# Attention mask accumulated into the score banks by the tensor engine, with exponentials read from PSUM, and a reordered start-up

A Trainium2 kernel in raw Bass, reviewed for correctness before it was run.

## The reference

~~~python
import math
import numpy as np
import jax
import jax.numpy as jnp
from jax import lax
D_MODEL = 1024
BATCH = 1
SEQ = 256
DEPTH = 2
HEAD_DIM = 64
DIL_PAIRS = ((128, 1), (512, 4), (2048, 16))
N_DIL_GROUPS = len(DIL_PAIRS)
HEADS_PER_DIL_GROUP = 4
N_HEADS_A = N_DIL_GROUPS * HEADS_PER_DIL_GROUP
N_HEADS_B = 8
MOBA_BLOCK = 256
MOBA_TOPK = 3
MOBA_Q_CHUNK = 32
ROPE_THETA = 500000.0
ROT_DIM = HEAD_DIM // 4
D_FF = 4 * D_MODEL
CONV_WIDTH = 3
RMS_EPS = 1e-6
WIDTH_A = N_HEADS_A * HEAD_DIM
WIDTH_A_OUT = HEADS_PER_DIL_GROUP * HEAD_DIM
WIDTH_B = N_HEADS_B * HEAD_DIM
SPLIT_SIZES = (WIDTH_A, WIDTH_A, WIDTH_A, WIDTH_B, WIDTH_B, WIDTH_B, D_MODEL, D_MODEL)
D_IN = sum(SPLIT_SIZES)
kernel_name = "hybrid_dilated_moba_gated_convffn"
def rmsnorm(x, g):
    xf = x.astype(jnp.float32)
    y = xf * lax.rsqrt(jnp.mean(xf * xf, axis=-1, keepdims=True) + RMS_EPS)
    return (y * g.astype(jnp.float32)).astype(x.dtype)
def partial_rope(t, positions):
    half = ROT_DIM // 2
    inv_freq = ROPE_THETA ** (-jnp.arange(0, ROT_DIM, 2, dtype=jnp.float32) / ROT_DIM)
    ang = positions.astype(jnp.float32)[:, None, :, None] * inv_freq
    cos = jnp.cos(ang).astype(t.dtype)
    sin = jnp.sin(ang).astype(t.dtype)
    x1 = t[..., :half]
    x2 = t[..., half:ROT_DIM]
    return jnp.concatenate([x1 * cos - x2 * sin, x2 * cos + x1 * sin, t[..., ROT_DIM:]], axis=-1)
def dilated_group_attention(q, k, v, window, dilation):
    B, H, S, Dh = q.shape
    L = S // dilation
    w = window // dilation
    nb = -(-L // w)
    Lp = nb * w
    def to_sub(t):
        t = t.reshape(B, H, L, dilation, Dh).transpose(0, 1, 3, 2, 4)
        t = jnp.pad(t, ((0, 0), (0, 0), (0, 0), (0, Lp - L), (0, 0)))
        return t.reshape(B, H, dilation, nb, w, Dh)
    qb, kb, vb = to_sub(q), to_sub(k), to_sub(v)
    def with_prev(t):
        prev = jnp.concatenate([jnp.zeros_like(t[:, :, :, :1]), t[:, :, :, :-1]], axis=3)
        return jnp.concatenate([prev, t], axis=4)
    k2, v2 = with_prev(kb), with_prev(vb)
    scores = jnp.einsum('bhrnqd,bhrnkd->bhrnqk', qb, k2).astype(jnp.float32) * (Dh ** -0.5)
    qi = jnp.arange(w)[:, None]
    kj = jnp.arange(2 * w)[None, :]
    dist = w + qi - kj
    band = (dist >= 0) & (dist <= w)
    blk = jnp.arange(nb)[:, None, None]
    valid = band[None] & ((blk > 0) | (kj[None] >= w))
    scores = jnp.where(valid, scores, -jnp.inf)
    lse = jax.nn.logsumexp(scores, axis=-1)
    p = jnp.exp(scores - lse[..., None])
    out = jnp.einsum('bhrnqk,bhrnkd->bhrnqd', p.astype(v.dtype), v2)
    out = out.reshape(B, H, dilation, Lp, Dh)[:, :, :, :L].transpose(0, 1, 3, 2, 4).reshape(B, H, S, Dh)
    lse = lse.reshape(B, H, dilation, Lp)[..., :L].transpose(0, 1, 3, 2).reshape(B, H, S)
    return out, lse
def dilated_mixture_attention(qa, ka, va):
    outs, lses = [], []
    for g, (window, dilation) in enumerate(DIL_PAIRS):
        sl = slice(g * HEADS_PER_DIL_GROUP, (g + 1) * HEADS_PER_DIL_GROUP)
        o, l = dilated_group_attention(qa[:, sl], ka[:, sl], va[:, sl], window, dilation)
        outs.append(o)
        lses.append(l)
    outs = jnp.stack(outs, axis=0)
    alpha = jax.nn.softmax(jnp.stack(lses, axis=0), axis=0)
    return jnp.sum(alpha[..., None].astype(outs.dtype) * outs, axis=0)
def moba_attention(q, k, v):
    B, H, S, Dh = q.shape
    nblk = -(-S // MOBA_BLOCK)
    Sp = nblk * MOBA_BLOCK
    pad = ((0, 0), (0, 0), (0, Sp - S), (0, 0))
    q, k, v = jnp.pad(q, pad), jnp.pad(k, pad), jnp.pad(v, pad)
    kb = k.reshape(B, H, nblk, MOBA_BLOCK, Dh)
    vb = v.reshape(B, H, nblk, MOBA_BLOCK, Dh)
    k_mean = jnp.mean(kb.astype(jnp.float32), axis=3)
    n_chunks = Sp // MOBA_Q_CHUNK
    chunks_per_block = MOBA_BLOCK // MOBA_Q_CHUNK
    k_eff = min(MOBA_TOPK, nblk)
    scale = Dh ** -0.5
    qc = q.reshape(B, H, n_chunks, MOBA_Q_CHUNK, Dh).transpose(2, 0, 1, 3, 4)
    bi = jnp.arange(B)[:, None, None, None]
    hi = jnp.arange(H)[None, :, None, None]
    def one_chunk(args):
        c, q_c = args
        blk = c // chunks_per_block
        gate = jnp.einsum('bhqd,bhnd->bhqn', q_c.astype(jnp.float32), k_mean)
        past = jnp.arange(nblk) < blk
        gate = jnp.where(past, gate, -jnp.inf)
        top_val, top_idx = lax.top_k(gate, k_eff)
        sel_valid = jnp.isfinite(top_val)
        k_sel = kb[bi, hi, top_idx]
        v_sel = vb[bi, hi, top_idx].reshape(B, H, MOBA_Q_CHUNK, k_eff * MOBA_BLOCK, Dh)
        qs = q_c * scale
        s_sel = jnp.einsum('bhqd,bhqjkd->bhqjk', qs, k_sel).astype(jnp.float32)
        s_sel = jnp.where(sel_valid[..., None], s_sel, -jnp.inf).reshape(B, H, MOBA_Q_CHUNK, k_eff * MOBA_BLOCK)
        k_own = lax.dynamic_index_in_dim(kb, blk, axis=2, keepdims=False)
        v_own = lax.dynamic_index_in_dim(vb, blk, axis=2, keepdims=False)
        s_own = jnp.einsum('bhqd,bhkd->bhqk', qs, k_own).astype(jnp.float32)
        q_pos = (c % chunks_per_block) * MOBA_Q_CHUNK + jnp.arange(MOBA_Q_CHUNK)
        causal = jnp.arange(MOBA_BLOCK)[None, :] <= q_pos[:, None]
        s_own = jnp.where(causal, s_own, -jnp.inf)
        p = jax.nn.softmax(jnp.concatenate([s_sel, s_own], axis=-1), axis=-1).astype(v.dtype)
        n_sel = k_eff * MOBA_BLOCK
        return (jnp.einsum('bhqk,bhqkd->bhqd', p[..., :n_sel], v_sel)
                + jnp.einsum('bhqk,bhkd->bhqd', p[..., n_sel:], v_own))
    outs = lax.map(one_chunk, (jnp.arange(n_chunks), qc))
    return outs.transpose(1, 2, 0, 3, 4).reshape(B, H, Sp, Dh)[:, :, :S]
def conv_ffn(h, w_up, conv_w, conv_b, w_down):
    S = h.shape[1]
    u = h @ w_up
    up = jnp.pad(u, ((0, 0), (CONV_WIDTH - 1, 0), (0, 0)))
    u = sum(up[:, j:j + S, :] * conv_w[j] for j in range(CONV_WIDTH)) + conv_b
    gate, val = jnp.split(u, 2, axis=-1)
    return (jax.nn.gelu(gate, approximate=True) * val) @ w_down
def setup_inputs(seed: int = 0) -> dict:
    key = jax.random.key(seed)
    ks = jax.random.split(key, 20)
    f32 = jnp.float32
    def nrm(k, shape, fan_in):
        return jax.random.normal(k, shape, f32) * (fan_in ** -0.5)
    def gain(k):
        return 1.0 + 0.02 * jax.random.normal(k, (DEPTH, D_MODEL), f32)
    x = jax.random.normal(ks[0], (BATCH, SEQ, D_MODEL), f32)
    offsets = jax.random.randint(ks[1], (BATCH,), 0, 4096, dtype=jnp.int32)
    positions = offsets[:, None] + jnp.arange(SEQ, dtype=jnp.int32)[None, :]
    return {
        "x": x,
        "positions": positions,
        "norm_pre_mix": gain(ks[2]),
        "w_in": nrm(ks[3], (DEPTH, D_MODEL, D_IN), D_MODEL),
        "b_gate": 0.01 * jax.random.normal(ks[4], (DEPTH, 2 * D_MODEL), f32),
        "w_proj_a": nrm(ks[5], (DEPTH, WIDTH_A_OUT, D_MODEL), WIDTH_A_OUT),
        "w_proj_b": nrm(ks[6], (DEPTH, WIDTH_B, D_MODEL), WIDTH_B),
        "w_out": nrm(ks[7], (DEPTH, D_MODEL, D_MODEL), D_MODEL),
        "norm_post_mix": gain(ks[8]),
        "norm_pre_ffn": gain(ks[9]),
        "w_up": nrm(ks[10], (DEPTH, D_MODEL, 2 * D_FF), D_MODEL),
        "conv_w": nrm(ks[11], (DEPTH, CONV_WIDTH, 2 * D_FF), CONV_WIDTH),
        "conv_b": 0.01 * jax.random.normal(ks[12], (DEPTH, 2 * D_FF), f32),
        "w_down": nrm(ks[13], (DEPTH, D_FF, D_MODEL), D_FF),
        "norm_post_ffn": gain(ks[14]),
    }
def reference(x, positions, norm_pre_mix, w_in, b_gate, w_proj_a, w_proj_b, w_out, norm_post_mix,
              norm_pre_ffn, w_up, conv_w, conv_b, w_down, norm_post_ffn):
    B, S, _ = x.shape
    split_idx = np.cumsum(SPLIT_SIZES)[:-1].tolist()
    def heads(t, n_heads):
        return t.reshape(B, S, n_heads, HEAD_DIM).transpose(0, 2, 1, 3)
    def merge_heads(t):
        return t.transpose(0, 2, 1, 3).reshape(B, S, -1)
    for l in range(DEPTH):
        h = rmsnorm(x, norm_pre_mix[l])
        proj = h @ w_in[l]
        qa, ka, va, qb, kb, vb, ga, gb = jnp.split(proj, split_idx, axis=-1)
        qa = partial_rope(heads(qa, N_HEADS_A), positions)
        ka = partial_rope(heads(ka, N_HEADS_A), positions)
        qb = partial_rope(heads(qb, N_HEADS_B), positions)
        kb = partial_rope(heads(kb, N_HEADS_B), positions)
        ya = merge_heads(dilated_mixture_attention(qa, ka, heads(va, N_HEADS_A)))
        yb = merge_heads(moba_attention(qb, kb, heads(vb, N_HEADS_B)))
        gate_a = jax.nn.sigmoid(ga + b_gate[l, :D_MODEL])
        gate_b = jax.nn.sigmoid(gb + b_gate[l, D_MODEL:])
        merged = gate_a * (ya @ w_proj_a[l]) + gate_b * (yb @ w_proj_b[l])
        x = x + rmsnorm(merged @ w_out[l], norm_post_mix[l])
        h = rmsnorm(x, norm_pre_ffn[l])
        x = x + rmsnorm(conv_ffn(h, w_up[l], conv_w[l], conv_b[l], w_down[l]), norm_post_ffn[l])
    return x
_drawn_inputs = setup_inputs
def setup_inputs(seed=0):
    import zlib
    import numpy as np
    out = dict(_drawn_inputs(seed))
    spreads = {}
    factors = {'b_gate': 8.0, 'conv_b': 4.574, 'norm_post_ffn': 3.515}
    for name, (base, spread) in spreads.items():
        noise = np.random.default_rng([zlib.crc32(name.encode()), seed]).standard_normal(out[name].shape)
        drawn = base * np.exp(spread * noise) if base else spread * noise
        out[name] = jnp.asarray(drawn.astype(out[name].dtype))
    for name, factor in factors.items():
        out[name] = (out[name] * factor).astype(out[name].dtype)
    return out
~~~

## The kernel before

This version passed the check below.

Parts that the change does not touch are left out, as marked.

~~~python
import math
from contextlib import ExitStack
import numpy as np
import concourse.bass as bass
from concourse import mybir
F32 = mybir.dt.float32
F32R = mybir.dt.float32r
BF16 = mybir.dt.bfloat16
I32 = mybir.dt.int32
ALU = mybir.AluOpType
ACT = mybir.ActivationFunctionType
AX_X = mybir.AxisListType.X
P = 128
SEQ = 256
TT = SEQ // P
D = 1024
KD = D // P
DEPTH = 2
HD = 64
HEADS_A, HEADS_B, GROUP = 12, 8, 4
NGRP_A = HEADS_A // GROUP
NGRP = (HEADS_A + HEADS_B) // GROUP
HEADS = HEADS_A + HEADS_B
GW = GROUP * HD
WIDTH_A, WIDTH_B = HEADS_A * HD, HEADS_B * HD
GATE_COL = 3 * WIDTH_A + 3 * WIDTH_B
DFF = 4 * D
NCH = DFF // P
HALF_ROT = 8
THETA = 500000.0
EPS = 1e-6
SCALE = HD ** -0.5
WINDOWS = ((128, 1), (512, 4), (2048, 16))
MASKED = -1e30
TILE = 2048
RING = 3
NTILE = 78
T_GATE, T_PA, T_PB, T_OUT, T_FFN = 15, 23, 24, 26, 30
Y = GW + WIDTH_B
KY = Y // P
C_CONV, C_CONVB, C_BGATE = 0, 192, 256
PROWS = (96, 96, 80)
NPRM = sum(PROWS)
STRIDE_STEPS = 7
MASK_STEPS = 1 + 2 + 2
ANGLE_STEPS = 1 + 1 + 2 + 3 + 1
TABLE_STEPS = ANGLE_STEPS + 2
MIX_BEFORE_EXP = 3
MIX_STEPS = 13
START_FILL, LAYER_FILL, FFN_FILL = 10, 16, 12
def build_trunk(nc, x, positions, norm_pre_mix, w_in, b_gate, w_proj_a, w_proj_b, w_out, norm_post_mix,
                norm_pre_ffn, w_up, conv_w, conv_b, w_down, norm_post_ffn, out):
    ctx = ExitStack()
    def sb(name, shape, dt=F32):
        return ctx.enter_context(nc.sbuf_tensor(name, shape, dt))
    def sem(name):
        return ctx.enter_context(nc.semaphore(name))
    w_raw = sb("w_raw", [P, RING, TILE])
    w_hi = sb("w_hi", [P, RING, TILE], F32R)
    w_lo = sb("w_lo", [P, RING, TILE], F32R)
    xs = sb("xs", [P, TT, D])
    junk = sb("junk", [P, TT, D], BF16)
    wide = sb("wide", [P, HEADS * TT * HD])
    hn = wide[:, 0:TT * D].rearrange("p (t d) -> p t d", t=TT)
    o_all = wide[:]
    hT_hi = sb("hT_hi", [P, KD, SEQ], F32R)
    hT_lo = sb("hT_lo", [P, KD, SEQ], F32R)
    g_pre = sb("g_pre", [P, 2, D])
    g_post = sb("g_post", [P, 2, D])
    half_x, half_acc = sb("half_x", [P, 2, TT, 2]), sb("half_acc", [P, 2, TT, 2])
    mean_x, mean_acc = sb("mean_x", [P, 2, TT]), sb("mean_acc", [P, 2, TT])
    rstd_x, rstd_acc = sb("rstd_x", [P, 2, TT]), sb("rstd_acc", [P, 2, TT])
    table_probe = sb("table_probe", [P, 1])
    minus_half = sb("minus_half", [P, 1])
    qkv = sb("qkv", [P, TT, 3, GW])
    rope_t = sb("rope_t", [P, 4, TT, 2 * GROUP, HALF_ROT])
    qkT = sb("qkT", [P, 2, 2 * SEQ])
    masked = sb("masked", [P, 2, 3 * P])
    probs = sb("probs", [P, 2, 3 * P])
    probsT = sb("probsT", [P, 2, 3 * P])
    mx = sb("mx", [P, GROUP, TT])
    nb = sb("nb", [P, GROUP, TT])
    den = sb("den", [P, GROUP, TT])
    nb_all = sb("nb_all", [P, HEADS * TT])
    den_all = sb("den_all", [P, HEADS * TT])
    mix_e = sb("mix_e", [P, HEADS_A * TT])
    mix_t = sb("mix_t", [P, 6, GROUP * TT])
    coef = sb("coef", [P, HEADS * TT])
    y = sb("y", [P, TT, Y])
    yT_hi = sb("yT_hi", [P, KY, SEQ], F32R)
    yT_lo = sb("yT_lo", [P, KY, SEQ], F32R)
    gates = sb("gates", [P, 2 * KD, SEQ])
    ag = gates[:, 0:KD, :].rearrange("p k n -> p (k n)").rearrange("p (t d) -> p t d", t=TT)
    conv = sb("conv", [P, 2, 2 * SEQ])
    prod = sb("prod", [P, 2, SEQ])
    act_hi = sb("act_hi", [P, 2, SEQ], F32R)
    act_lo = sb("act_lo", [P, 2, SEQ], F32R)
    ident = sb("ident", [P, P])
    ident_b = sb("ident_b", [P, P], BF16)
    mask = sb("mask", [P, NGRP, 3 * P], BF16)
    dist = sb("dist", [P, 3 * P], I32)
    dist_m = sb("dist_m", [P, 3 * P], I32)
    prm_rows = sb("prm_rows", [PROWS[0], 3, P])
# ... lines 104 to 112 left out
    ps = ctx.enter_context(nc.psum_tensor("ps", [P, 8, 512], F32))
    B_S, B_PT, B_T, B_O, B_ACC = 3, 5, 6, 7, 4
# ... lines 115 to 119 left out
    pos_landed = sem("pos_landed")
    gpre_landed = [sem(f"gpre_landed{s}") for s in range(2)]
    gpost_landed = sem("gpost_landed")
    ident_made = sem("ident_made")
    dist_made = sem("dist_made")
    stride_made = sem("stride_made")
    mask_step = sem("mask_step")
    prm_tr = sem("prm_tr")
    prm_made = sem("prm_made")
    bgate_made = sem("bgate_made")
    table_step = sem("table_step")
    sin_made = sem("sin_made")
    tables_loaded = sem("tables_loaded")
    x_ready = [sem(f"x_ready{t}") for t in range(TT)]
    acc_sq = sem("acc_sq")
    ag_made = sem("ag_made")
    acc_mean = sem("acc_mean")
    acc_rstd = sem("acc_rstd")
    x_sq = sem("x_sq")
    x_mean = sem("x_mean")
    x_rstd = sem("x_rstd")
    h_ready = sem("h_ready")
    h_tr = sem("h_tr")
    hT_hi_made = sem("hT_hi_made")
    hT_lo_made = sem("hT_lo_made")
    proj_ev = sem("proj_ev")
    rope_step = sem("rope_step")
    rope_done = sem("rope_done")
    qk_tr = sem("qk_tr")
    qk_ev = sem("qk_ev")
    scores_done = sem("scores_done")
    masked_made = sem("masked_made")
    mx_made = sem("mx_made")
    nb_made = sem("nb_made")
    exp_done = sem("exp_done")
    pt_done = sem("pt_done")
    pt_ev = sem("pt_ev")
    pv_done = sem("pv_done")
    o_ev = sem("o_ev")
    mix_step = sem("mix_step")
    mix_exp = sem("mix_exp")
    y_tr = sem("y_tr")
    yT_hi_made = sem("yT_hi_made")
    yT_lo_made = sem("yT_lo_made")
# ... lines 164 to 188 left out
    def wait_x(eng, l, s, t, b):
        if s == 0:
            eng.wait_ge(x_ready[t], l * 4 + 16)
        else:
            eng.wait_ge(x_ready[t], l * 4 + (16 + b + 1))
    def wait_acc(eng, l, s, t):
        if t == 0:
# ... lines 196 to 200 left out
    def branch_bank(v):
        return (v + B_ACC) % 8
    def head_count(l, a, h):
        return l * HEADS + a * GROUP + h + 1
    block = ctx.enter_context(nc.Block())
    @block.sync
    def _(sp):
        sp.dma_start(pos_i[:], positions.rearrange("o (t p) -> p (o t)", p=P),
                     allow_slow_non_contiguous=True).then_inc(pos_landed, 16)
        sp.dma_start(xs[:, 0, :], x[0, 0:P, :]).then_inc(x_ready[0], 16)
        def load(l, j, i, halves):
            sp.wait_ge(lo_made, nth(l, j, i) + 1)
# ... lines 213 to 230 left out
        def gain(l, to, g, landed):
            sp.dma_start(to, g[bass.ds(l, 1), :].to_broadcast([P, D])).then_inc(landed, 16)
        with sp.Fori(0, DEPTH) as l:
            gain(l, g_pre[:, 0, :], norm_pre_mix, gpre_landed[0])
# ... lines 235 to 264 left out
        for t in range(TT):
            sp.wait_ge(x_ready[t], 16 + 4 * DEPTH)
            sp.dma_start(out[0, t * P:(t + 1) * P, :], xs[:, t, :]).then_inc(stored, 16)
        sp.wait_ge(stored, 16 * TT)
    @block.gpsimd
    def _(pool):
        pool.memset(ident[:], 0.0).then_inc(mask_step, 1)
        pool.wait_ge(mask_step, 1)
        pool.affine_select(out=ident[:], in_=ident[:], pattern=[[-1, P]], compare_op=ALU.not_equal, fill=1.0,
                           base=0, channel_multiplier=1).then_inc(ident_made, 1)
        for f in range(HALF_ROT):
            pool.memset(freq[:, f:f + 1], float(np.float32(THETA ** (-f / HALF_ROT))))
        pool.iota(dist[:, 0:P], [[-1, P]], base=0, channel_multiplier=1)
        pool.iota(dist[:, P:3 * P], [[-1, 2 * P]], base=P, channel_multiplier=1).then_inc(dist_made, 1)
        pool.wait_ge(stride_made, STRIDE_STEPS)
        for lo, n, base in ((0, P, 0), (P, 2 * P, P)):
            m = mask[:, :, lo:lo + n]
            pool.affine_select(out=m, in_=m, pattern=[[0, NGRP], [-1, n]], compare_op=ALU.is_ge, fill=MASKED,
                               base=base, channel_multiplier=1).then_inc(mask_step, 1)
        for g, (window, _) in enumerate(WINDOWS):
            if window < SEQ:
                pool.wait_ge(mask_step, 3)
                for lo, n, base in ((0, P, 0), (P, 2 * P, P)):
                    m = mask[:, g, lo:lo + n]
                    pool.affine_select(out=m, in_=m, pattern=[[1, n]], compare_op=ALU.is_ge, fill=MASKED,
                                       base=window - base, channel_multiplier=-1).then_inc(mask_step, 1)
        pool.wait_ge(table_step, TABLE_STEPS)
        def root(l, s, t, mean, mean_made, rstd, rstd_made):
            pool.wait_ge(mean_made, tile_count(l, s, t))
            pool.tensor_tensor(rstd[:, s, t:t + 1], mean[:, s, t:t + 1], minus_half[:], ALU.pow).then_inc(rstd_made, 1)
        def root_acc(l, s, t):
            root(l, s, t, mean_acc, acc_mean, rstd_acc, acc_rstd)
        def root_x(l, s, t):
            root(l, s, t, mean_x, x_mean, rstd_x, x_rstd)
        pool.memset(minus_half[:], -0.5).then_inc(mask_step, 1)
        pool.wait_ge(mask_step, MASK_STEPS + 1)
        with pool.Fori(0, DEPTH) as l:
            for t in range(TT):
                root_x(l, 0, t)
            with pool.Fori(0, NGRP) as i:
                pool.wait_ge(proj_ev, l * 15 + i * 3 + 2)
                qk = qkv[:, :, 0:2, :].rearrange("p t c (h d) -> p t (c h) d", d=HD)
                x1, x2 = qk[:, :, :, 0:HALF_ROT], qk[:, :, :, HALF_ROT:2 * HALF_ROT]
# ... lines 308 to 310 left out
                last.then_inc(rope_step, 1)
                pool.wait_ge(rope_step, l * NGRP + i + 1)
                pool.tensor_tensor(x1, rope_t[:, 0], rope_t[:, 1], ALU.subtract)
                pool.tensor_tensor(x2, rope_t[:, 2], rope_t[:, 3], ALU.add).then_inc(rope_done, 1)
                pool.wait_ge(rope_done, l * NGRP + i + 1)
            for u in range(4):
                pool.wait_ge(mg_read, l * 8 + 5 + u)
                a, b = gates[:, 2 * u:2 * u + 2, :], gates[:, KD + 2 * u:KD + 2 * u + 2, :]
                pool.tensor_tensor(a, a, b, ALU.add).then_inc(mg_sum, 1)
            for t in range(TT):
                root_acc(l, 0, t)
                root_x(l, 1, t)
            def product(i, u, first):
                pool.wait_ge(gelu_done, l * NCH + i * 2 + u + 1)
                if not first:
                    pool.wait_ge(act_lo_made, l * NCH + i * 2 + u - 1)
                pool.tensor_tensor(prod[:, u, :], conv[:, u, 0:SEQ], conv[:, u, SEQ:2 * SEQ],
                                   ALU.mult).then_inc(prod_done, 1)
            product(0, 0, True)
            product(0, 1, True)
# ... lines 331 to 336 left out
    def _(act):
# ... lines 338 to 346 left out
        def square_x(l, s, t):
            mean_halves(l, s, t, lambda b: xs[:, t, half(b)], half_x, x_sq, lambda b: wait_x(act, l, s, t, b))
        def square_acc(l, s, t):
            def ready(b):
# ... lines 351 to 355 left out
        def norm_hi(l, s, t):
            for b in range(2):
                act.wait_ge(h_tr, half_count(l, s, t, b))
                act.activation(hT_hi[:, 4 * b:4 * b + 4, t * P:(t + 1) * P],
                               ps[:, B_ACC + 2 * t + b, :].rearrange("p (k n) -> p k n", k=4),
                               ACT.Copy).then_inc(hT_hi_made, 1)
        def evacuate(l, i, c, first):
            used(act, l, c, i)
            if not first and c == 0:
                act.wait_ge(qk_tr, l * 10 + i * 2)
            if not first and c == 2:
                act.wait_ge(pv_done, l * HEADS + i * GROUP)
            act.activation(qkv[:, :, c, :], ps[:, c, :].rearrange("p (t n) -> p t n", t=TT),
                           ACT.Copy).then_inc(proj_ev, 1)
        def gate_tanh(l, g):
            used(act, l, T_GATE + g)
            for v in range(2):
                blk = 2 * g + v
                last = act.activation(gates[:, blk, :], ps[:, g % 3, v * SEQ:(v + 1) * SEQ], ACT.Tanh, scale=0.5,
                                      bias=bgate2[:, blk:blk + 1])
            last.then_inc(gate_ev, 1)
        def exponentials(l, a, h, first):
            act.wait_ge(nb_made, head_count(l, a, h))
            if not first:
                act.wait_ge(pt_done, head_count(l, a, h - 2))
            e = h % 2
            for t, lo, hi in ((0, 0, P), (1, P, 3 * P)):
                last = act.activation(probs[:, e, lo:hi], masked[:, e, lo:hi], ACT.Exp,
                                      bias=nb[:, h, t:t + 1], accum_out=den[:, h, t:t + 1])
            last.then_inc(exp_done, 1)
        def three_tiles(l, j, i, finish, attention, first=False):
            group = i - 1
            split_hi(l, j + 2, i)
            if attention:
                exponentials(l, group, 0, first)
                exponentials(l, group, 1, first)
            finish(0)
            if attention:
                exponentials(l, group, 2, False)
            split_hi(l, j + 3, i)
            if attention:
                exponentials(l, group, 3, False)
            finish(1)
            split_hi(l, j + 4, i)
            finish(2)
        act.wait_ge(table_step, ANGLE_STEPS)
        act.dma_start(xs[:, 1, :], x[0, P:2 * P, :]).then_inc(x_ready[1], 16)
        act.activation(sin[:], angle[:, 4], ACT.Sin)
        act.activation(angle[:, 5], angle[:, 4], ACT.Sin, scale=0.5).then_inc(sin_made, 1)
        def load_tables(n):
            act.wait_ge(tables_loaded, n)
            act.activation(table_probe[:], minus_half[:], ACT.Tanh).then_inc(tables_loaded, 1)
        act.wait_ge(mask_step, MASK_STEPS + 1)
        act.activation(table_probe[:], minus_half[:], ACT.Tanh).then_inc(tables_loaded, 1)
        with act.Fori(0, DEPTH) as l:
            for t in range(TT):
                square_x(l, 0, t)
                split_hi(l, t)
                norm_hi(l, 0, t)
            three_tiles(l, 0, 0, lambda c: evacuate(l, 0, c, True), False)
            act.wait_ge(prm_made, l + 1)
            act.mul(bgate2[:], prm[:, C_BGATE:C_BGATE + 2 * KD], 0.5).then_inc(bgate_made, 1)
            three_tiles(l, 0, 1, lambda c: evacuate(l, 1, c, False), True, first=True)
            with act.Fori(2, NGRP) as i:
                three_tiles(l, 0, i, lambda c: evacuate(l, i, c, False), True)
            act.wait_ge(bgate_made, l + 1)
            three_tiles(l, 0, NGRP, lambda c: gate_tanh(l, c), True)
            for g in range(3, 8):
                split_hi(l, T_GATE + g + 2)
                if g == 4:
                    act.wait_ge(mix_step, l * MIX_STEPS + MIX_BEFORE_EXP)
                    act.activation(mix_e[:], mix_e[:], ACT.Exp).then_inc(mix_exp, 1)
                gate_tanh(l, g)
                if g == 6:
                    for b in range(KY // 2):
                        act.wait_ge(y_tr, l * 3 + (b + 1))
                        act.activation(yT_hi[:, 2 * b:2 * b + 2, :], ps[:, B_S + b, :].rearrange(
                            "p (k n) -> p k n", k=2), ACT.Copy).then_inc(yT_hi_made, 1)
            split_hi(l, T_PB + 1)
            split_hi(l, T_OUT)
            for u in range(4):
# ... lines 437 to 439 left out
                act.activation(hT_hi[:, 2 * u:2 * u + 2, :], gates[:, 2 * u:2 * u + 2, :], ACT.Copy,
                               scale=0.5).then_inc(mg_hi, 1)
            for j in range(T_OUT + 2, T_FFN + 1):
                split_hi(l, j)
# ... lines 444 to 461 left out
            def gelu(i, u):
                act.wait_ge(conv_done, l * NCH + i * 2 + (u + 1))
                act.activation(conv[:, u, 0:SEQ], conv[:, u, 0:SEQ], ACT.Gelu_apprx_tanh).then_inc(gelu_done, 1)
            def round_act(i, u, to=act_hi):
                act.wait_ge(prod_done, l * NCH + i * 2 + (u + 1))
                act.activation(to[:, u, :], prod[:, u, :], ACT.Copy).then_inc(act_hi_made, 1)
            affine(T_FFN, 0, 0, 0, True)
            split_hi(l, T_FFN + 3)
            gelu(0, 0)
            affine(T_FFN + 1, 0, 0, 1, True)
            split_hi(l, T_FFN + 4)
            gelu(0, 1)
            def two_blocks(i, m, last):
# ... lines 475 to 478 left out
                gelu(i, 0)
                affine(T_FFN + 3, m, i, 1, False)
                if not last:
                    split_hi(l, T_FFN + 6, m)
                gelu(i, 1)
                if not last:
                    split_hi(l, T_FFN + 7, m)
            with act.Fori(1, NCH // 2 - 1) as i:
                two_blocks(i, i - 1, False)
            two_blocks(NCH // 2 - 1, NCH // 2 - 2, True)
            for u in range(2):
                round_act(NCH // 2 - 1, u, yT_hi)
            load_tables(l + 1)
            for t in range(TT):
                square_acc(l, 1, t)
    @block.vector
    def _(dve):
        def split_lo(l, j, i=0):
            dve.wait_ge(hi_made, nth(l, j, i) + 1)
            s = j % RING
            dve.tensor_tensor(w_lo[:, s, :], w_raw[:, s, :], w_hi[:, s, :], ALU.subtract).then_inc(lo_made, 1)
        def row_mean(l, s, t):
            dve.wait_ge(x_sq, half_count(l, s, t, 1))
            dve.tensor_scalar(mean_x[:, s, t:t + 1], half_x[:, s, t, 0:1], half_x[:, s, t, 1:2], EPS, ALU.add,
                              ALU.add).then_inc(x_mean, 1)
        def norm_rows(l, s, t):
            if t == 0:
                dve.wait_ge(gpre_landed[s], l * 16 + 16)
            dve.wait_ge(x_rstd, tile_count(l, s, t))
            for b in range(2):
                wait_x(dve, l, s, t, b)
                dve.scalar_tensor_tensor(hn[:, t, half(b)], xs[:, t, half(b)], rstd_x[:, s, t:t + 1],
                                         g_pre[:, s, half(b)], ALU.mult, ALU.mult).then_inc(h_ready, 1)
        def norm_lo(l, s, t, b):
            dve.wait_ge(hT_hi_made, half_count(l, s, t, b))
            to = (slice(None), slice(4 * b, 4 * b + 4), slice(t * P, (t + 1) * P))
            dve.tensor_tensor(hT_lo[to], ps[:, B_ACC + 2 * t + b, :].rearrange("p (k n) -> p k n", k=4), hT_hi[to],
                              ALU.subtract).then_inc(hT_lo_made, 1)
        def add_normed(l, s, t):
            if s == 0 and t == 0:
                dve.wait_ge(gpost_landed, l * 32 + 32)
            wait_acc(dve, l, s, t)
            for n, b in enumerate((1, 0)):
                if b == 0:
                    dve.wait_ge(acc_sq, half_count(l, s, t, 0))
                dve.tensor_tensor(ag[:, t, half(b)], ps[:, B_ACC + 2 * t + b, :], g_post[:, s, half(b)],
                                  ALU.mult).then_inc(ag_made, 1)
            dve.wait_ge(acc_sq, half_count(l, s, t, 1))
            dve.tensor_scalar(mean_acc[:, s, t:t + 1], half_acc[:, s, t, 0:1], half_acc[:, s, t, 1:2], EPS, ALU.add,
                              ALU.add).then_inc(acc_mean, 1)
            dve.wait_ge(ag_made, half_count(l, s, t, 1))
            dve.wait_ge(acc_rstd, tile_count(l, s, t))
            for b in range(2):
                dve.scalar_tensor_tensor(xs[:, t, half(b)], ag[:, t, half(b)], rstd_acc[:, s, t:t + 1],
                                         xs[:, t, half(b)], ALU.mult, ALU.add).then_inc(x_ready[t], 1)
        def take_qkT(l, a, pair):
            dve.wait_ge(qk_tr, l * 10 + a * 2 + (pair + 1))
            dve.tensor_copy(qkT[:, pair, :], ps[:, B_T, :]).then_inc(qk_ev, 1)
        def maxima(l, a, h, first):
            if h == 0 and not first:
                dve.wait_ge(o_ev, (l * NGRP + a) * 3)
            dve.wait_ge(scores_done, head_count(l, a, h))
            if not (first and h < 2):
                dve.wait_ge(exp_done, head_count(l, a, h - 2))
            e = h % 2
            dve.scalar_tensor_tensor(masked[:, e, :], ps[:, B_S + e, 0:3 * P], SCALE, mask[:].rearrange(
                "p g n -> p (g n)")[:, bass.ds(a * (3 * P), 3 * P)], ALU.mult, ALU.add).then_inc(masked_made, 1)
            dve.wait_ge(masked_made, head_count(l, a, h))
            dve.tensor_reduce(mx[:, h, 0:1], masked[:, e, 0:P], AX_X, ALU.max)
            dve.tensor_reduce(mx[:, h, 1:2], masked[:, e, P:3 * P], AX_X, ALU.max).then_inc(mx_made, 1)
            dve.wait_ge(mx_made, head_count(l, a, h))
            dve.tensor_scalar(nb[:, h, :], mx[:, h, :], -1.0, None, ALU.mult).then_inc(nb_made, 1)
        def take_probsT(l, a, h, first):
            dve.wait_ge(pt_done, head_count(l, a, h))
            if not first:
                dve.wait_ge(pv_done, head_count(l, a, h - 2))
            dve.tensor_copy(probsT[:, h % 2, :], ps[:, B_PT, 0:3 * P]).then_inc(pt_ev, 1)
        def put_away(l, a):
            dve.wait_ge(pv_done, head_count(l, a, GROUP - 1))
            n = GROUP * TT
            dve.tensor_scalar(o_all[:, bass.ds(a * (n * HD), n * HD)], ps[:, B_O, :], 1.0, None,
                              ALU.mult).then_inc(o_ev, 1)
            for to, of in ((nb_all, nb), (den_all, den)):
                dve.tensor_scalar(to[:, bass.ds(a * n, n)], of[:].rearrange("p h t -> p (h t)"), 1.0, None,
                                  ALU.mult).then_inc(o_ev, 1)
        def three_tiles(l, j, i, attention, first=False):
            group = i - 1
# ... lines 566 to 574 left out
            split_lo(l, j + 3, i)
            if attention:
                take_probsT(l, group, 1, first)
                maxima(l, group, 3, first)
                take_probsT(l, group, 2, False)
            split_lo(l, j + 4, i)
            if attention:
                take_probsT(l, group, 3, False)
                put_away(l, group)
        dve.sem_inc(lo_made, RING)
        dve.wait_ge(ident_made, 1)
        dve.tensor_copy(ident_b[:], ident[:]).then_inc(ident_made, 1)
        dve.wait_ge(dist_made, 1)
        step = 0
        for g in range(NGRP):
            dil = WINDOWS[g][1] if g < NGRP_A else 1
            if dil == 1:
                dve.memset(mask[:, g, :], 0.0).then_inc(stride_made, 1)
                step += 1
            else:
                dve.tensor_scalar(dist_m[:], dist[:], dil - 1, None, ALU.bitwise_and).then_inc(stride_made, 1)
                dve.wait_ge(stride_made, step + 1)
                dve.tensor_scalar(mask[:, g, :], dist_m[:], 0, MASKED, ALU.is_gt, ALU.mult).then_inc(stride_made, 1)
                dve.wait_ge(stride_made, step + 2)
                step += 2
        assert step == STRIDE_STEPS
        step = 0
        def table(ins):
            nonlocal step
            ins.then_inc(table_step, 1)
            step += 1
            dve.wait_ge(table_step, step)
        dve.wait_ge(pos_landed, 16)
        table(dve.tensor_copy(pos_f[:], pos_i[:]))
        table(dve.tensor_tensor(angle[:, 0], pos_f[:].rearrange("p (t o) -> p t o", o=1).to_broadcast([P, TT, HALF_ROT]),
                                freq[:].rearrange("p (o d) -> p o d", o=1).to_broadcast([P, TT, HALF_ROT]), ALU.mult))
        c1 = 6.28125
        c2 = math.floor((2 * math.pi - c1) * 2 ** 20) / 2 ** 20
        c3 = 2 * math.pi - c1 - c2
        table(dve.tensor_scalar(turns[:], angle[:, 0], 1 / (2 * math.pi), None, ALU.mult))
        table(dve.tensor_copy(angle[:, 1], turns[:]))
        for s, (of, c) in enumerate(((0, c1), (2, c2), (3, c3))):
            table(dve.scalar_tensor_tensor(angle[:, 2 + s], angle[:, 1], -c, angle[:, of], ALU.mult, ALU.add))
        pi = float(np.nextafter(np.float32(math.pi), np.float32(0)))
        table(dve.tensor_scalar(angle[:, 4], angle[:, 4], pi, -pi, ALU.min, ALU.max))
        assert step == ANGLE_STEPS
        dve.wait_ge(sin_made, 1)
        table(dve.tensor_tensor(cos[:], angle[:, 5], angle[:, 5], ALU.mult))
        table(dve.tensor_scalar(cos[:], cos[:], -2.0, 1.0, ALU.mult, ALU.add))
        assert step == TABLE_STEPS
        dve.wait_ge(mask_step, MASK_STEPS)
        with dve.Fori(0, DEPTH) as l:
            for t in range(TT):
                row_mean(l, 0, t)
                norm_rows(l, 0, t)
                if t == 0:
                    split_lo(l, 0)
                norm_lo(l, 0, t, 0)
                norm_lo(l, 0, t, 1)
                if t == 1:
                    split_lo(l, 1)
            three_tiles(l, 0, 0, False)
            dve.wait_ge(prm_tr, l + 1)
            dve.tensor_copy(prm[:], ps[:, B_PT, 0:NPRM]).then_inc(prm_made, 1)
            three_tiles(l, 0, 1, True, first=True)
            with dve.Fori(2, NGRP) as i:
                three_tiles(l, 0, i, True)
            three_tiles(l, 0, NGRP, True)
            n = GROUP * TT
            count = 0
# ... lines 645 to 653 left out
            def by_group(buf):
                return buf[:, 0:NGRP_A * n].rearrange("p (g n) -> p g n", n=n)
            dve.wait_ge(o_ev, (l * NGRP + NGRP) * 3)
            mix(dve.tensor_tensor(mix_t[:, 0, :], of_group(nb_all, 0), of_group(nb_all, 1), ALU.min))
            mix(dve.tensor_tensor(mix_t[:, 1, :], mix_t[:, 0, :], of_group(nb_all, 2), ALU.min))
# ... lines 659 to 672 left out
            def by_head(ap):
                return ap.rearrange("p (c d) -> p c d", d=HD)
            def as_y(cols, heads):
                return y[:, :, cols:cols + heads * HD].rearrange("p t (h d) -> p h t d", d=HD)
            oa = o_all[:, 0:wa * HD]
# ... lines 678 to 693 left out
            def gated(v):
# ... lines 695 to 698 left out
                else:
                    dve.wait_ge(mg_done, l * 6 + (v + 1 if v < 3 else v))
                g = gates[:, 2 * v:2 * v + 2, :]
                dve.scalar_tensor_tensor(g, g, 1.0, ps[:, branch_bank(v), :].rearrange("p (k n) -> p k n", k=2), ALU.add,
                                         ALU.mult).then_inc(mg_read, 1)
            def merged_lo(u):
                dve.wait_ge(mg_hi, l * 4 + (u + 1))
                dve.scalar_tensor_tensor(hT_lo[:, 2 * u:2 * u + 2, :], gates[:, 2 * u:2 * u + 2, :], 0.5,
                                         hT_hi[:, 2 * u:2 * u + 2, :], ALU.mult, ALU.subtract).then_inc(mg_lo, 1)
            gated(0)
            split_lo(l, T_PB + 1)
# ... lines 710 to 768 left out
    def _(pe):
        def passes(out, a_hi, a_lo, b_hi, b_lo, start, stop):
            pe.matmul(out, a_hi, b_hi, start=start, stop=False)
            pe.matmul(out, a_hi, b_lo, start=False, stop=False)
            return pe.matmul(out, a_lo, b_hi, start=False, stop=stop)
        def cols(t):
            return slice(t * P, (t + 1) * P)
        def split_ready(l, j, i=0):
            pe.wait_ge(lo_made, nth(l, j, i) + 1 + RING)
        def tile(j, pattern, **dims):
            return (w_hi[:, j % RING, :].rearrange(pattern, **dims), w_lo[:, j % RING, :].rearrange(pattern, **dims))
        def turn_h(l, s, t):
# ... lines 781 to 803 left out
        def gate_block(l, g, v):
            if v == 0:
                split_ready(l, T_GATE + g)
                if g < 3:
                    pe.wait_ge(proj_ev, l * 15 + (13 + g))
                else:
                    pe.wait_ge(gate_ev, l * 8 + (g - 2))
            hi, lo = tile(T_GATE + g, "p (k n) -> p k n", k=KD)
            for k in range(KD):
                last = passes(ps[:, g % 3, v * SEQ:(v + 1) * SEQ], hi[:, k, cols(v)], lo[:, k, cols(v)],
                              hT_hi[:, k, :], hT_lo[:, k, :], k == 0, k == KD - 1)
            if v == 1:
                last.then_inc(tile_used, 1)
        def turn_qk(l, a, pair, first):
            pe.wait_ge(rope_done, l * NGRP + a + 1)
            if not first:
                pe.wait_ge(qk_ev, l * 10 + a * 2 + pair)
            for c in range(2):
                for t in range(TT):
                    last = pe.transpose(ps[:, B_T, (2 * c + t) * P:(2 * c + t + 1) * P],
                                        qkv[:, t, c, pair * P:(pair + 1) * P], ident[:])
            last.then_inc(qk_tr, 1)
        def scores(l, a, h, first):
            pe.wait_ge(qk_ev, l * 10 + a * 2 + (h // 2 + 1))
            if not first:
                pe.wait_ge(masked_made, head_count(l, a, h - 2))
            e = h % 2
            r = slice(e * HD, (e + 1) * HD)
            q, k = qkT[r, h // 2, 0:SEQ], qkT[r, h // 2, SEQ:2 * SEQ]
            for t, lo, n in ((0, 0, P), (1, P, 2 * P)):
                last = pe.matmul(ps[:, B_S + e, lo:lo + n], q[:, cols(t)], k[:, 0:n], start=True, stop=True)
            last.then_inc(scores_done, 1)
        def turn_probs(l, a, h, first):
            pe.wait_ge(exp_done, head_count(l, a, h))
            if first:
                pe.wait_ge(prm_made, l + 1)
            else:
                pe.wait_ge(pt_ev, head_count(l, a, h - 1))
            for b in range(3):
                last = pe.transpose(ps[:, B_PT, cols(b)], probs[:, h % 2, cols(b)], ident[:])
            last.then_inc(pt_done, 1)
        def times_v(l, a, h, first):
            if h == 0:
                pe.wait_ge(proj_ev, l * 15 + a * 3 + 3)
                if not first:
                    pe.wait_ge(o_ev, (l * NGRP + a) * 3)
            pe.wait_ge(pt_ev, head_count(l, a, h))
            e = h % 2
            v = slice(h * HD, (h + 1) * HD)
            o0, o1 = (ps[:, B_O, (h * TT + t) * HD:(h * TT + t + 1) * HD] for t in range(TT))
            pe.matmul(o0, probsT[:, e, cols(0)], qkv[:, 0, 2, v], start=True, stop=True)
            pe.matmul(o1, probsT[:, e, cols(1)], qkv[:, 0, 2, v], start=True, stop=False)
            pe.matmul(o1, probsT[:, e, cols(2)], qkv[:, 1, 2, v], start=False, stop=True).then_inc(pv_done, 1)
        def three_tiles(l, i, half, first=False):
            a = i - 1
# ... lines 859 to 869 left out
            scores(l, a, 3, False)
            half(1, 1)
            times_v(l, a, 1, first)
            turn_probs(l, a, 2, False)
            half(2, 0)
            times_v(l, a, 2, first)
            turn_probs(l, a, 3, False)
            half(2, 1)
            times_v(l, a, 3, first)
        pe.sem_inc(tile_used, RING)
        pe.wait_ge(ident_made, 2)
        keep_clock(START_FILL)
        with pe.Fori(0, DEPTH) as l:
            keep_clock(LAYER_FILL)
            turn_h(l, 0, 0)
            project(l, 0, 0, 0, True)
            turn_h(l, 0, 1)
            project(l, 0, 0, 1, True)
            for c in (1, 2):
                for t in range(TT):
                    project(l, 0, c, t, True)
            pe.wait_ge(prm_landed, l * 64 + 64)
            at = 0
            for b, n in enumerate(PROWS):
                last = pe.transpose(ps[:, B_PT, at:at + n], prm_rows[0:n, b, :], ident[0:n, 0:n])
                at += n
            last.then_inc(prm_tr, 1)
            three_tiles(l, 1, lambda c, t: project(l, 1, c, t, False), first=True)
            with pe.Fori(2, NGRP) as i:
                three_tiles(l, i, lambda c, t: project(l, i, c, t, False))
            three_tiles(l, NGRP, lambda c, t: gate_block(l, c, t))
            for g in range(3, 8):
                if g == 7:
# ... lines 903 to 993 left out
_INS = ["x", "positions", "norm_pre_mix", "w_in", "b_gate", "w_proj_a", "w_proj_b", "w_out", "norm_post_mix",
        "norm_pre_ffn", "w_up", "conv_w", "conv_b", "w_down", "norm_post_ffn"]
def kernel(**inputs):
# ... lines 997 to 1002 left out
    for name in _INS:
        a = _np.ascontiguousarray(inputs[name])
        arrays[f"in_{name}"] = a
        args.append(nc.dram_tensor(f"in_{name}", a.shape, _mybir.dt.from_np(a.dtype), kind="ExternalInput").ap())
    o = nc.dram_tensor("out_0", (1, SEQ, D), _mybir.dt.float32, kind="ExternalOutput").ap()
# ... lines 1008 to 1011 left out
~~~

## The change

The mask addition leaves the vector engine. A bf16 identity matmul writes the mask into the score bank and the query-key matmul accumulates on top, so maxima and exponentials read PSUM directly and the `masked` buffer and its semaphore go. Causality is folded into the vector engine's mask construction, which saves two gpsimd passes. Start-up is reordered so the rope angles are computed before the mask and the sine activations begin earlier, and the activation-table preloads are dropped.

~~~diff
--- before.py
+++ after.py
@@ -41,14 +41,14 @@
 C_CONV, C_CONVB, C_BGATE = 0, 192, 256
 PROWS = (96, 96, 80)
 NPRM = sum(PROWS)
 STRIDE_STEPS = 7
-MASK_STEPS = 1 + 2 + 2
+MASK_STEPS = 1 + 2
 ANGLE_STEPS = 1 + 1 + 2 + 3 + 1
 TABLE_STEPS = ANGLE_STEPS + 2
 MIX_BEFORE_EXP = 3
 MIX_STEPS = 13
-START_FILL, LAYER_FILL, FFN_FILL = 10, 16, 12
+START_FILL, LAYER_FILL, FFN_FILL = 6, 16, 12
 def build_trunk(nc, x, positions, norm_pre_mix, w_in, b_gate, w_proj_a, w_proj_b, w_out, norm_post_mix,
                 norm_pre_ffn, w_up, conv_w, conv_b, w_down, norm_post_ffn, out):
     ctx = ExitStack()
     def sb(name, shape, dt=F32):
@@ -69,14 +69,12 @@
     g_post = sb("g_post", [P, 2, D])
     half_x, half_acc = sb("half_x", [P, 2, TT, 2]), sb("half_acc", [P, 2, TT, 2])
     mean_x, mean_acc = sb("mean_x", [P, 2, TT]), sb("mean_acc", [P, 2, TT])
     rstd_x, rstd_acc = sb("rstd_x", [P, 2, TT]), sb("rstd_acc", [P, 2, TT])
-    table_probe = sb("table_probe", [P, 1])
     minus_half = sb("minus_half", [P, 1])
     qkv = sb("qkv", [P, TT, 3, GW])
     rope_t = sb("rope_t", [P, 4, TT, 2 * GROUP, HALF_ROT])
     qkT = sb("qkT", [P, 2, 2 * SEQ])
-    masked = sb("masked", [P, 2, 3 * P])
     probs = sb("probs", [P, 2, 3 * P])
     probsT = sb("probsT", [P, 2, 3 * P])
     mx = sb("mx", [P, GROUP, TT])
     nb = sb("nb", [P, GROUP, TT])
@@ -128,9 +126,8 @@
     prm_made = sem("prm_made")
     bgate_made = sem("bgate_made")
     table_step = sem("table_step")
     sin_made = sem("sin_made")
-    tables_loaded = sem("tables_loaded")
     x_ready = [sem(f"x_ready{t}") for t in range(TT)]
     acc_sq = sem("acc_sq")
     ag_made = sem("ag_made")
     acc_mean = sem("acc_mean")
@@ -147,9 +144,8 @@
     rope_done = sem("rope_done")
     qk_tr = sem("qk_tr")
     qk_ev = sem("qk_ev")
     scores_done = sem("scores_done")
-    masked_made = sem("masked_made")
     mx_made = sem("mx_made")
     nb_made = sem("nb_made")
     exp_done = sem("exp_done")
     pt_done = sem("pt_done")
@@ -276,15 +272,10 @@
             pool.memset(freq[:, f:f + 1], float(np.float32(THETA ** (-f / HALF_ROT))))
         pool.iota(dist[:, 0:P], [[-1, P]], base=0, channel_multiplier=1)
         pool.iota(dist[:, P:3 * P], [[-1, 2 * P]], base=P, channel_multiplier=1).then_inc(dist_made, 1)
         pool.wait_ge(stride_made, STRIDE_STEPS)
-        for lo, n, base in ((0, P, 0), (P, 2 * P, P)):
-            m = mask[:, :, lo:lo + n]
-            pool.affine_select(out=m, in_=m, pattern=[[0, NGRP], [-1, n]], compare_op=ALU.is_ge, fill=MASKED,
-                               base=base, channel_multiplier=1).then_inc(mask_step, 1)
         for g, (window, _) in enumerate(WINDOWS):
             if window < SEQ:
-                pool.wait_ge(mask_step, 3)
                 for lo, n, base in ((0, P, 0), (P, 2 * P, P)):
                     m = mask[:, g, lo:lo + n]
                     pool.affine_select(out=m, in_=m, pattern=[[1, n]], compare_op=ALU.is_ge, fill=MASKED,
                                        base=window - base, channel_multiplier=-1).then_inc(mask_step, 1)
@@ -379,9 +370,9 @@
             if not first:
                 act.wait_ge(pt_done, head_count(l, a, h - 2))
             e = h % 2
             for t, lo, hi in ((0, 0, P), (1, P, 3 * P)):
-                last = act.activation(probs[:, e, lo:hi], masked[:, e, lo:hi], ACT.Exp,
+                last = act.activation(probs[:, e, lo:hi], ps[:, B_S + e, lo:hi], ACT.Exp, scale=SCALE,
                                       bias=nb[:, h, t:t + 1], accum_out=den[:, h, t:t + 1])
             last.then_inc(exp_done, 1)
         def three_tiles(l, j, i, finish, attention, first=False):
             group = i - 1
@@ -398,16 +389,11 @@
             finish(1)
             split_hi(l, j + 4, i)
             finish(2)
         act.wait_ge(table_step, ANGLE_STEPS)
-        act.dma_start(xs[:, 1, :], x[0, P:2 * P, :]).then_inc(x_ready[1], 16)
         act.activation(sin[:], angle[:, 4], ACT.Sin)
         act.activation(angle[:, 5], angle[:, 4], ACT.Sin, scale=0.5).then_inc(sin_made, 1)
-        def load_tables(n):
-            act.wait_ge(tables_loaded, n)
-            act.activation(table_probe[:], minus_half[:], ACT.Tanh).then_inc(tables_loaded, 1)
-        act.wait_ge(mask_step, MASK_STEPS + 1)
-        act.activation(table_probe[:], minus_half[:], ACT.Tanh).then_inc(tables_loaded, 1)
+        act.dma_start(xs[:, 1, :], x[0, P:2 * P, :]).then_inc(x_ready[1], 16)
         with act.Fori(0, DEPTH) as l:
             for t in range(TT):
                 square_x(l, 0, t)
                 split_hi(l, t)
@@ -487,9 +473,8 @@
                 two_blocks(i, i - 1, False)
             two_blocks(NCH // 2 - 1, NCH // 2 - 2, True)
             for u in range(2):
                 round_act(NCH // 2 - 1, u, yT_hi)
-            load_tables(l + 1)
             for t in range(TT):
                 square_acc(l, 1, t)
     @block.vector
     def _(dve):
@@ -537,18 +522,13 @@
         def maxima(l, a, h, first):
             if h == 0 and not first:
                 dve.wait_ge(o_ev, (l * NGRP + a) * 3)
             dve.wait_ge(scores_done, head_count(l, a, h))
-            if not (first and h < 2):
-                dve.wait_ge(exp_done, head_count(l, a, h - 2))
-            e = h % 2
-            dve.scalar_tensor_tensor(masked[:, e, :], ps[:, B_S + e, 0:3 * P], SCALE, mask[:].rearrange(
-                "p g n -> p (g n)")[:, bass.ds(a * (3 * P), 3 * P)], ALU.mult, ALU.add).then_inc(masked_made, 1)
-            dve.wait_ge(masked_made, head_count(l, a, h))
-            dve.tensor_reduce(mx[:, h, 0:1], masked[:, e, 0:P], AX_X, ALU.max)
-            dve.tensor_reduce(mx[:, h, 1:2], masked[:, e, P:3 * P], AX_X, ALU.max).then_inc(mx_made, 1)
+            S = ps[:, B_S + h % 2, :]
+            dve.tensor_reduce(mx[:, h, 0:1], S[:, 0:P], AX_X, ALU.max)
+            dve.tensor_reduce(mx[:, h, 1:2], S[:, P:3 * P], AX_X, ALU.max).then_inc(mx_made, 1)
             dve.wait_ge(mx_made, head_count(l, a, h))
-            dve.tensor_scalar(nb[:, h, :], mx[:, h, :], -1.0, None, ALU.mult).then_inc(nb_made, 1)
+            dve.tensor_scalar(nb[:, h, :], mx[:, h, :], -SCALE, None, ALU.mult).then_inc(nb_made, 1)
         def take_probsT(l, a, h, first):
             dve.wait_ge(pt_done, head_count(l, a, h))
             if not first:
                 dve.wait_ge(pv_done, head_count(l, a, h - 2))
@@ -583,22 +563,8 @@
                 put_away(l, group)
         dve.sem_inc(lo_made, RING)
         dve.wait_ge(ident_made, 1)
         dve.tensor_copy(ident_b[:], ident[:]).then_inc(ident_made, 1)
-        dve.wait_ge(dist_made, 1)
-        step = 0
-        for g in range(NGRP):
-            dil = WINDOWS[g][1] if g < NGRP_A else 1
-            if dil == 1:
-                dve.memset(mask[:, g, :], 0.0).then_inc(stride_made, 1)
-                step += 1
-            else:
-                dve.tensor_scalar(dist_m[:], dist[:], dil - 1, None, ALU.bitwise_and).then_inc(stride_made, 1)
-                dve.wait_ge(stride_made, step + 1)
-                dve.tensor_scalar(mask[:, g, :], dist_m[:], 0, MASKED, ALU.is_gt, ALU.mult).then_inc(stride_made, 1)
-                dve.wait_ge(stride_made, step + 2)
-                step += 2
-        assert step == STRIDE_STEPS
         step = 0
         def table(ins):
             nonlocal step
             ins.then_inc(table_step, 1)
@@ -617,13 +583,26 @@
             table(dve.scalar_tensor_tensor(angle[:, 2 + s], angle[:, 1], -c, angle[:, of], ALU.mult, ALU.add))
         pi = float(np.nextafter(np.float32(math.pi), np.float32(0)))
         table(dve.tensor_scalar(angle[:, 4], angle[:, 4], pi, -pi, ALU.min, ALU.max))
         assert step == ANGLE_STEPS
+        dve.wait_ge(dist_made, 1)
+        steps = 0
+        for g in range(NGRP):
+            dil = WINDOWS[g][1] if g < NGRP_A else 1
+            if dil == 1:
+                dve.tensor_scalar(mask[:, g, :], dist[:], 0, MASKED, ALU.is_lt, ALU.mult).then_inc(stride_made, 1)
+                steps += 1
+            else:
+                dve.tensor_scalar(dist_m[:], dist[:], SEQ + dil - 1, None, ALU.bitwise_and).then_inc(stride_made, 1)
+                dve.wait_ge(stride_made, steps + 1)
+                dve.tensor_scalar(mask[:, g, :], dist_m[:], 0, MASKED, ALU.is_gt, ALU.mult).then_inc(stride_made, 1)
+                dve.wait_ge(stride_made, steps + 2)
+                steps += 2
+        assert steps == STRIDE_STEPS
         dve.wait_ge(sin_made, 1)
         table(dve.tensor_tensor(cos[:], angle[:, 5], angle[:, 5], ALU.mult))
         table(dve.tensor_scalar(cos[:], cos[:], -2.0, 1.0, ALU.mult, ALU.add))
         assert step == TABLE_STEPS
-        dve.wait_ge(mask_step, MASK_STEPS)
         with dve.Fori(0, DEPTH) as l:
             for t in range(TT):
                 row_mean(l, 0, t)
                 norm_rows(l, 0, t)
@@ -825,14 +804,17 @@
             last.then_inc(qk_tr, 1)
         def scores(l, a, h, first):
             pe.wait_ge(qk_ev, l * 10 + a * 2 + (h // 2 + 1))
             if not first:
-                pe.wait_ge(masked_made, head_count(l, a, h - 2))
+                pe.wait_ge(exp_done, head_count(l, a, h - 2))
             e = h % 2
             r = slice(e * HD, (e + 1) * HD)
             q, k = qkT[r, h // 2, 0:SEQ], qkT[r, h // 2, SEQ:2 * SEQ]
             for t, lo, n in ((0, 0, P), (1, P, 2 * P)):
-                last = pe.matmul(ps[:, B_S + e, lo:lo + n], q[:, cols(t)], k[:, 0:n], start=True, stop=True)
+                S = ps[:, B_S + e, lo:lo + n]
+                m = mask[:].rearrange("p g n -> p (g n)")[:, bass.ds(a * (3 * P) + lo, n)]
+                pe.matmul(S, ident_b[:], m, start=True, stop=False)
+                last = pe.matmul(S, q[:, cols(t)], k[:, 0:n], start=False, stop=True)
             last.then_inc(scores_done, 1)
         def turn_probs(l, a, h, first):
             pe.wait_ge(exp_done, head_count(l, a, h))
             if first:
@@ -878,8 +860,9 @@
             times_v(l, a, 3, first)
         pe.sem_inc(tile_used, RING)
         pe.wait_ge(ident_made, 2)
         keep_clock(START_FILL)
+        pe.wait_ge(mask_step, MASK_STEPS)
         with pe.Fori(0, DEPTH) as l:
             keep_clock(LAYER_FILL)
             turn_h(l, 0, 0)
             project(l, 0, 0, 0, True)
~~~

## The check

The check is the build for the chip, then a run in the instruction-level simulator with its race detector on. The run must end, and the outputs must be finite and agree with the reference within bounds. The ways it can end:

A. it passes
B. a data race: two accesses to the same memory (SBUF, PSUM or DRAM) that nothing orders, a PSUM bank conflict among them
C. a semaphore race: a wait that different increments can meet, or an increment or clear that is not ordered with a wait and can change what the wait sees
D. deadlock or hang: instructions wait on each other for ever, whether the build finds the cycle, the simulator stops, or the run times out
E. NaN or inf turns up in an output or on the way
F. wrong values: finite, but they differ from the reference by more than the check allows
G. a read of memory that was never written or still holds another tile's data, or an access out of bounds
H. the build refuses the kernel: no space, an operand or instruction that the hardware rules do not allow, or a check of the builder such as low-precision accumulation
I. the chip stops the program with an error

## The review, before the run

**Mask values.** `dist` runs from -127 to 255. For dilations 4 and 16 the constants are 259 and 271. Bit 8 is set in every negative value of that range and clear in 0..255, so `> 0` marks both future keys and off-stride keys. Dilation 1 uses `is_lt`. Group 0 still gets its window from two `affine_select` calls.

**Counts.** `stride_made` reaches 1+2+2+1+1 = 7. `mask_step` is 1 for the identity, then 2 and 3, which matches `MASK_STEPS = 3`. The `minus_half` memset makes it 4, which gpsimd awaits. The PE's `pe.wait_ge(mask_step, MASK_STEPS)` covers the vector writes through gpsimd's `stride_made` wait. `dist_m` is reused only after `steps + 2`.

**Score accumulation.** In each range the mask matmul has `start=True` and q·k has `start=False`. The second range's start clears the written-bits of the whole bank (the Trainium skill, "PSUM — Partial Sum Buffer") but not its data, and the first range is already complete. Both groups are closed in order, so the sums hold.

**Score banks.** DVE reads after `scores_done`. ACT reads after `nb_made`, so the two do not meet on one bank. PE overwrites after `exp_done` of h-2, which implies both reads finished. For h = 0 and 1 of a later group this is the previous group's h = 2 and 3. After the last group, `turn_probs` has waited for every `exp_done`, so later PE use of banks 3 and 4 is ordered.

**Deadlock.** `scores(h)` needs `exp_done(h-2)`, which needs `pt_done(h-4)`, always from the group before. ACT issues exponentials 0 and 1 before `finish(0)`. There is no cycle.

**`mx`, `nb`, `den`.** Reuse across groups is held by `o_ev` at h = 0 and by `put_away` waiting for the last `pv_done`. Dropping the `exp_done` wait from `maxima` is safe because `scores_done` now implies it.

**Numerics.** `nb = -SCALE*mx` and `Exp(SCALE*S + nb)` give the old value. Masked entries come to about -1.25e29 and give 0. The diagonal is never masked.

**Start-up order: the place that deserves least trust.** Gpsimd fills `freq` with eight instructions, `pool.memset(freq[:, f:f + 1], ...)`, none of which increments anything. They come after the `affine_select` that raises `ident_made` and before the second `iota`, whose `.then_inc(dist_made, 1)` is the first signal covering them.

DVE reads `freq[:]` in the second `table(...)`, the multiply into `angle[:, 0]`. Before the change `dve.wait_ge(dist_made, 1)` stood ahead of it and published `freq` as well as `dist`. That wait has moved, with the mask loop, to after `assert step == ANGLE_STEPS`.

The waits left in front of the read are these:
- `ident_made >= 1` is raised before the first `freq` memset.
- `pos_landed >= 16` comes from an SP DMA and says nothing about gpsimd.
- `table_step` at this point counts only DVE's own increments.

So gpsimd's eight writes and DVE's read of the same bytes have no ordering edge. The engines run independent streams (the Trainium skill, "Trainium Architecture — The Big Picture"). The positions DMA costs about 2 µs, so the memsets probably land first and the numbers probably come out right. That is timing, not order, and the race detector should report it. If the read did come first, it would see never-written bytes.

The repair is to put `dve.wait_ge(dist_made, 1)` back before the angle product, or to give the last `freq` memset its own increment and wait.

**Build.** bf16 operands into an fp32 bank and a register-based slice of `mask` on PE look legal.

A 10%, B 78%, C 2%, D 2%, E 1%, F 2%, G 3%, H 2%, I 0%.
Forecast: B

## The result

The version failed with a data race.

~~~text
RaceCondition: Single-core race (core 0)
READ(freq) without proper synchronization with prior op WRITE(freq) which is Pool instruction #8, but this READ is only synchronized with Pool instructions through #7.
Prior Instruction I-566 :  PL Memset out=[dt.float32@freq_set:[[8, 128], [1, 1]]] mode=Const constant=1065353216 
Current Instruction I-1403 : DVE TensorTensor wait:S[table_step]>=1 out=[dt.float32@angle_set:[[96, 128], [1, 16]]] in=[dt.float32@pos_f_set:[[2, 128], [1, 2], [0, 8]], dt.float32@freq_set:[[8, 128], [0, 2], [1, 8]]] op=AluOpType.mult  update:S[table_step]++1
~~~

## The repair

A later version passed the same check. Against the failing version:

~~~diff
--- before.py
+++ after.py
@@ -113,18 +113,19 @@
     w_landed = [sem(f"w_landed{s}") for s in range(RING)]
     hi_made = sem("hi_made")
     lo_made = sem("lo_made")
     tile_used = sem("tile_used")
     prm_landed = sem("prm_landed")
     pos_landed = sem("pos_landed")
     gpre_landed = [sem(f"gpre_landed{s}") for s in range(2)]
     gpost_landed = sem("gpost_landed")
     ident_made = sem("ident_made")
+    freq_made = sem("freq_made")
     dist_made = sem("dist_made")
     stride_made = sem("stride_made")
     mask_step = sem("mask_step")
     prm_tr = sem("prm_tr")
     prm_made = sem("prm_made")
     bgate_made = sem("bgate_made")
     table_step = sem("table_step")
     sin_made = sem("sin_made")
     x_ready = [sem(f"x_ready{t}") for t in range(TT)]
@@ -263,19 +264,20 @@
             sp.dma_start(out[0, t * P:(t + 1) * P, :], xs[:, t, :]).then_inc(stored, 16)
         sp.wait_ge(stored, 16 * TT)
     @block.gpsimd
     def _(pool):
         pool.memset(ident[:], 0.0).then_inc(mask_step, 1)
         pool.wait_ge(mask_step, 1)
         pool.affine_select(out=ident[:], in_=ident[:], pattern=[[-1, P]], compare_op=ALU.not_equal, fill=1.0,
                            base=0, channel_multiplier=1).then_inc(ident_made, 1)
         for f in range(HALF_ROT):
-            pool.memset(freq[:, f:f + 1], float(np.float32(THETA ** (-f / HALF_ROT))))
+            last = pool.memset(freq[:, f:f + 1], float(np.float32(THETA ** (-f / HALF_ROT))))
+        last.then_inc(freq_made, 1)
         pool.iota(dist[:, 0:P], [[-1, P]], base=0, channel_multiplier=1)
         pool.iota(dist[:, P:3 * P], [[-1, 2 * P]], base=P, channel_multiplier=1).then_inc(dist_made, 1)
         pool.wait_ge(stride_made, STRIDE_STEPS)
         for g, (window, _) in enumerate(WINDOWS):
             if window < SEQ:
                 for lo, n, base in ((0, P, 0), (P, 2 * P, P)):
                     m = mask[:, g, lo:lo + n]
                     pool.affine_select(out=m, in_=m, pattern=[[1, n]], compare_op=ALU.is_ge, fill=MASKED,
                                        base=window - base, channel_multiplier=-1).then_inc(mask_step, 1)
@@ -565,18 +567,19 @@
         dve.wait_ge(ident_made, 1)
         dve.tensor_copy(ident_b[:], ident[:]).then_inc(ident_made, 1)
         step = 0
         def table(ins):
             nonlocal step
             ins.then_inc(table_step, 1)
             step += 1
             dve.wait_ge(table_step, step)
         dve.wait_ge(pos_landed, 16)
+        dve.wait_ge(freq_made, 1)
         table(dve.tensor_copy(pos_f[:], pos_i[:]))
         table(dve.tensor_tensor(angle[:, 0], pos_f[:].rearrange("p (t o) -> p t o", o=1).to_broadcast([P, TT, HALF_ROT]),
                                 freq[:].rearrange("p (o d) -> p o d", o=1).to_broadcast([P, TT, HALF_ROT]), ALU.mult))
         c1 = 6.28125
         c2 = math.floor((2 * math.pi - c1) * 2 ** 20) / 2 ** 20
         c3 = 2 * math.pi - c1 - c2
         table(dve.tensor_scalar(turns[:], angle[:, 0], 1 / (2 * math.pi), None, ALU.mult))
         table(dve.tensor_copy(angle[:, 1], turns[:]))
         for s, (of, c) in enumerate(((0, c1), (2, c2), (3, c3))):
~~~

## Which parts matter

Each of these was run through the same check:

- only the part of the repair at lines 122 to 122 (from `dist_made = sem("dist_made")`) of the failing version: failed with a data race, as before
- the repair without its part at lines 272 to 272 (from `pool.memset(freq[:, f:f + 1], float(np.float32(THETA ** (-f / HALF_ROT`) of the failing version: deadlocked ("DeadlockException: Deadlock detected! / simulate(): machine quiescent with 15 timeline(s) still parked — deadlock: /   core 0 I-1402: parked on SemWait { wait: SyncWait { sync_type: semaphore, id: 112, ant_name: Some("freq_made"), wait_mode: sem_ge_imm, wait_value: Some(1), wait_reg: None }, receive_overhead_ns: 7 }")
- the repair without its part at lines 574 to 574 (from `table(dve.tensor_copy(pos_f[:], pos_i[:]))`) of the failing version: failed with a data race, as before

## Why

**What needs ordering.** Gpsimd writes `freq` with eight instructions, `pool.memset(freq[:, f:f + 1], float(np.float32(THETA ** (-f / HALF_ROT))))`, and none of them increments a semaphore. DVE reads all eight columns in the product that writes `angle[:, 0]`.

**What ordered it before.** In gpsimd's program the eight memsets stand between the `affine_select` that raises `ident_made` and the second `iota`, which ends in `.then_inc(dist_made, 1)`. The old DVE code ran `dve.wait_ge(dist_made, 1)` ahead of the mask loop, and the mask loop ahead of the angle table. That wait was written for `dist`, but it also ordered the `freq` writes before the product. The change moved the wait, with the mask loop, to after `assert step == ANGLE_STEPS`. The product now comes first.

**What is left.** On the way to the product DVE passes three kinds of wait. `dve.wait_ge(ident_made, 1)` is met by gpsimd's `affine_select`, just before the first memset. `dve.wait_ge(pos_landed, 16)` is met by a DMA from SP. The `table_step` waits are met at this point by DVE's own increments. None of them covers even the first memset.

**The message.** The current instruction is a DVE `TensorTensor` with `op=AluOpType.mult`, reading `pos_f_set` and `freq_set` and writing `angle_set`, behind `wait:S[table_step]>=1`. That is the angle product after the `pos_f` copy. The prior instruction writes one column with `constant=1065353216`, which is 0x3F800000, the bits of 1.0. `THETA ** 0` is 1.0, so this is the memset for `f = 0`. The tool calls it Pool instruction #8 and says the read is synchronised through #7. That fits a last edge taken from the `ident_made` instruction directly in front of it.

**The repair.** It adds a semaphore `freq_made`, increments it on the last of the eight memsets, and puts `dve.wait_ge(freq_made, 1)` before the `pos_f` copy. The increment comes after all eight writes and the wait before the read, so the missing edge now exists. This cures the fault and does not merely silence the check. The wait sits one instruction earlier than it must, since the copy does not read `freq`.

**What the part runs decide.**
- The declaration alone failed with a data race, as before. It orders nothing by itself and only gives the other two lines a name.
- Without the wait, the run also failed with a data race, as before.
- Without the increment, the run deadlocked. In code order the waiter is DVE's `dve.wait_ge(freq_made, 1)`, and no instruction anywhere raises `freq_made`. There is no holder to reach, so the wait can never be met.

Increment and wait are therefore both needed.

**What had no part in it.** The repaired version keeps the PSUM mask accumulation, the exponentials read from the score banks, the `exp_done` wait in `scores`, the new mask arithmetic and the dropped table loads. It passed, so none of these causes a failure in this check.

**Not settled.** Putting `dve.wait_ge(dist_made, 1)` back before the product should also restore the edge, but would hold the angles behind both `iota` instructions (not run). The message reports the write as prior and stops there. The evidence does not show whether the values in that run would have been right.

## On a chip

It could do harm: the engines run independent instruction streams ordered only by semaphores (the Trainium skill, "Trainium Architecture — The Big Picture"), so DVE may multiply by `freq` columns not yet written and spoil the rope tables used in both layers. Whether it would happen depends on how eight small memsets race against two DVE copies and the positions DMA, and nothing shown measures that on a chip.

## The review in hindsight

The review was right in both cause and letter. The deciding step was to treat the moved `dve.wait_ge(dist_made, 1)` as covering everything gpsimd wrote before that increment, not only `dist`. It then listed the waits that still precede the product. Its remark that `ident_made` "is raised before the first `freq` memset" matches the tool's "#8" against "through #7".

One flaw is real, though it did not affect the forecast. The review says "The positions DMA costs about 2 µs, so the memsets probably land first". That compares the DMA with the memsets alone. The code shows gpsimd first running `pool.memset(ident[:], 0.0)`, a wait and the `affine_select`, and DVE waiting for that same `ident_made`. The real margin after `ident_made` may be only the `ident_b` copy and the `pos_f` copy, so the DMA time gives no assurance.

The first repair it offered, restoring the `dist_made` wait, was not run. The second, an increment on the last `freq` memset with its own wait, is the repair that passed.

## What to carry to other kernels

When a wait is moved or deleted, list every write the producing engine issued before the matching increment, not only the buffer the semaphore is named after. Each of those writes whose reader now stands ahead of the wait needs another edge. Small constants set up by instructions without an increment can lose their cover when start-up code is reordered. A new semaphore needs both its increment and its wait: here leaving out the wait kept the race, and leaving out the increment deadlocked the run.
